# Loading the first row tile of x in two halves from the Activation queue, with its completion semaphores

A Trainium2 kernel in raw Bass, reviewed for correctness before it was run.

## The reference

~~~python
import math
import jax, jax.numpy as jnp
from jax import lax
import numpy as np
D_MODEL = 1024
BATCH = 1
SEQ = 256
DEPTH = 2
CHUNK = 64
N_MIXERS = 2
N_HEADS_A = 16
HEAD_DIM_A = D_MODEL // N_HEADS_A
LEFT_CHUNKS = 8
BAND = (LEFT_CHUNKS + 1) * CHUNK
REL_CLIP = 128
N_HEADS_B = 16
HEAD_DIM_B = D_MODEL // N_HEADS_B
SB_BLOCK = 128
D_FF = 2816
ALPHA = (2.0 * DEPTH) ** 0.25
BETA = (8.0 * DEPTH) ** -0.25
LN_EPS = 1e-5
N_A_LAYERS = (DEPTH + N_MIXERS - 1) // N_MIXERS
N_B_LAYERS = DEPTH // N_MIXERS
kernel_name = "hybrid_chunked_relbias_stickbreaking_macaron_deepnorm"
def layer_norm(x, g, b):
    xf = x.astype(jnp.float32)
    mu = jnp.mean(xf, axis=-1, keepdims=True)
    var = jnp.mean(jnp.square(xf - mu), axis=-1, keepdims=True)
    y = (xf - mu) * lax.rsqrt(var + LN_EPS)
    return (y * g.astype(jnp.float32) + b.astype(jnp.float32)).astype(x.dtype)
def swiglu(x, w_gate, w_up, w_down):
    return (jax.nn.silu(x @ w_gate) * (x @ w_up)) @ w_down
def rel_bias_band(rel_table):
    i = np.arange(CHUNK)[:, None]
    j = np.arange(BAND)[None, :]
    rel = (np.clip(i - j + LEFT_CHUNKS * CHUNK, -REL_CLIP, REL_CLIP) + REL_CLIP).astype(np.int32)
    return jnp.transpose(rel_table[rel], (2, 0, 1))
def chunked_rel_attention(x, w_qkv, w_o, rel_table):
    B, S, _ = x.shape
    n_chunks = S // CHUNK
    qkv = (x @ w_qkv).reshape(B, S, 3, N_HEADS_A, HEAD_DIM_A)
    q, k, v = qkv[:, :, 0], qkv[:, :, 1], qkv[:, :, 2]
    pad = LEFT_CHUNKS * CHUNK
    k_pad = jnp.pad(k, ((0, 0), (pad, 0), (0, 0), (0, 0)))
    v_pad = jnp.pad(v, ((0, 0), (pad, 0), (0, 0), (0, 0)))
    bias = rel_bias_band(rel_table).astype(jnp.float32)
    key_offset = jnp.arange(BAND) - pad
    scale = HEAD_DIM_A ** -0.5
    def one_chunk(c):
        start = c * CHUNK
        q_c = lax.dynamic_slice_in_dim(q, start, CHUNK, axis=1)
        k_c = lax.dynamic_slice_in_dim(k_pad, start, BAND, axis=1)
        v_c = lax.dynamic_slice_in_dim(v_pad, start, BAND, axis=1)
        s = jnp.einsum('bqhd,bkhd->bhqk', q_c, k_c,
                       preferred_element_type=jnp.float32) * scale + bias
        valid = (start + key_offset) >= 0
        s = jnp.where(valid[None, None, None, :], s, -jnp.inf)
        p = jax.nn.softmax(s, axis=-1).astype(v_c.dtype)
        return jnp.einsum('bhqk,bkhd->bqhd', p, v_c)
    out = lax.map(one_chunk, jnp.arange(n_chunks))
    out = jnp.transpose(out, (1, 0, 2, 3, 4)).reshape(B, S, D_MODEL)
    return out @ w_o
def stick_breaking_attention(x, w_qkv, w_o):
    B, S, _ = x.shape
    qkv = (x @ w_qkv).reshape(B, S, 3, N_HEADS_B, HEAD_DIM_B)
    q, k, v = qkv[:, :, 0], qkv[:, :, 1], qkv[:, :, 2]
    scale = HEAD_DIM_B ** -0.5
    outs = []
    for blk in range(S // SB_BLOCK):
        q0 = blk * SB_BLOCK
        kv_len = q0 + SB_BLOCK
        q_b = q[:, q0:kv_len]
        k_b = k[:, :kv_len]
        v_b = v[:, :kv_len]
        z = jnp.einsum('bqhd,bkhd->bhqk', q_b, k_b,
                       preferred_element_type=jnp.float32) * scale
        t_pos = q0 + jnp.arange(SB_BLOCK)[:, None]
        s_pos = jnp.arange(kv_len)[None, :]
        causal = s_pos < t_pos
        log_beta = jnp.where(causal, jax.nn.log_sigmoid(z), -jnp.inf)
        log_1m_beta = jnp.where(causal, jax.nn.log_sigmoid(-z), 0.0)
        stick = lax.cumsum(log_1m_beta, axis=log_1m_beta.ndim - 1, reverse=True) - log_1m_beta
        a = jnp.exp(log_beta + stick).astype(v_b.dtype)
        outs.append(jnp.einsum('bhqk,bkhd->bqhd', a, v_b))
    out = jnp.concatenate(outs, axis=1).reshape(B, S, D_MODEL)
    return out @ w_o
def setup_inputs(seed: int = 0) -> dict:
    key = jax.random.key(seed)
    ks = jax.random.split(key, 16)
    d_sc = D_MODEL ** -0.5
    f_sc = D_FF ** -0.5
    x = jax.random.normal(ks[0], (BATCH, SEQ, D_MODEL), jnp.float32)
    def qkv_weights(k, n):
        kq, kk, kv = jax.random.split(k, 3)
        wq = jax.random.normal(kq, (n, D_MODEL, D_MODEL), jnp.float32) * d_sc
        wk = jax.random.normal(kk, (n, D_MODEL, D_MODEL), jnp.float32) * d_sc
        wv = jax.random.normal(kv, (n, D_MODEL, D_MODEL), jnp.float32) * (d_sc * BETA)
        return jnp.concatenate([wq, wk, wv], axis=-1)
    w_qkv_a = qkv_weights(ks[1], N_A_LAYERS)
    w_o_a = jax.random.normal(ks[2], (N_A_LAYERS, D_MODEL, D_MODEL), jnp.float32) * (d_sc * BETA)
    rel_bias = jax.random.normal(ks[3], (2 * REL_CLIP + 1, N_HEADS_A), jnp.float32) * 0.5
    w_qkv_b = qkv_weights(ks[4], N_B_LAYERS)
    w_o_b = jax.random.normal(ks[5], (N_B_LAYERS, D_MODEL, D_MODEL), jnp.float32) * (d_sc * BETA)
    ffn_w_gate = jax.random.normal(ks[6], (DEPTH, 2, D_MODEL, D_FF), jnp.float32) * d_sc
    ffn_w_up = jax.random.normal(ks[7], (DEPTH, 2, D_MODEL, D_FF), jnp.float32) * d_sc
    ffn_w_down = jax.random.normal(ks[8], (DEPTH, 2, D_FF, D_MODEL), jnp.float32) * (f_sc * BETA)
    ln_g = 1.0 + 0.02 * jax.random.normal(ks[9], (DEPTH, 3, D_MODEL), jnp.float32)
    ln_b = 0.02 * jax.random.normal(ks[10], (DEPTH, 3, D_MODEL), jnp.float32)
    return {"x": x, "w_qkv_a": w_qkv_a, "w_o_a": w_o_a, "rel_bias": rel_bias,
            "w_qkv_b": w_qkv_b, "w_o_b": w_o_b, "ffn_w_gate": ffn_w_gate,
            "ffn_w_up": ffn_w_up, "ffn_w_down": ffn_w_down, "ln_g": ln_g, "ln_b": ln_b}
def reference(x, w_qkv_a, w_o_a, rel_bias, w_qkv_b, w_o_b, ffn_w_gate, ffn_w_up,
              ffn_w_down, ln_g, ln_b):
    for i in range(DEPTH):
        h = swiglu(x, ffn_w_gate[i, 0], ffn_w_up[i, 0], ffn_w_down[i, 0])
        x = layer_norm(ALPHA * x + 0.5 * h, ln_g[i, 0], ln_b[i, 0])
        j = i // N_MIXERS
        if i % N_MIXERS == 0:
            y = chunked_rel_attention(x, w_qkv_a[j], w_o_a[j], rel_bias)
        else:
            y = stick_breaking_attention(x, w_qkv_b[j], w_o_b[j])
        x = layer_norm(ALPHA * x + y, ln_g[i, 1], ln_b[i, 1])
        h = swiglu(x, ffn_w_gate[i, 1], ffn_w_up[i, 1], ffn_w_down[i, 1])
        x = layer_norm(ALPHA * x + 0.5 * h, ln_g[i, 2], ln_b[i, 2])
    return x
_drawn_inputs = setup_inputs
def setup_inputs(seed=0):
    import zlib
    import numpy as np
    out = dict(_drawn_inputs(seed))
    spreads = {}
    factors = {'rel_bias': 4.443}
    for name, (base, spread) in spreads.items():
        noise = np.random.default_rng([zlib.crc32(name.encode()), seed]).standard_normal(out[name].shape)
        drawn = base * np.exp(spread * noise) if base else spread * noise
        out[name] = __import__('jax').numpy.asarray(drawn.astype(out[name].dtype))
    for name, factor in factors.items():
        out[name] = (out[name] * factor).astype(out[name].dtype)
    return out
~~~

## The kernel before

This version failed with a semaphore race:

~~~text
SemaphoreRace: PE (I-582) waits for semaphore $111 x_loaded0 >= 16, which can be met by Activation (I-4462) (incremented it to 16) and also by Activation (I-4463) (incremented it to 32): on hardware the wait may pass after either.
~~~

Parts that the change does not touch are left out, as marked.

~~~python
from contextlib import ExitStack
import concourse.bass as bass
from concourse import mybir
F32 = mybir.dt.float32
F32R = mybir.dt.float32r
ALU = mybir.AluOpType
ACT = mybir.ActivationFunctionType
AX_X = mybir.AxisListType.X
P = 128
SEQ, D, FF, HEADS, HD = 256, 1024, 2816, 16, 64
DEPTH = 2
ROWS = SEQ // P
KD = D // P
KF = FF // P
HALF = D // 2
CHUNK_F = 256
CHUNKS = FF // CHUNK_F
CLIP = 128
ATT_CHUNK = 64
GROUP = 4
GROUPS = HEADS // GROUP
PAIRS = HEADS // 2
SCALE = HD ** -0.5
ALPHA = (2.0 * DEPTH) ** 0.25
EPS = 1e-5
MASKED = 1e30
EARLY = [(0, 0, 1), (0, 1, 2), (0, 2, 3), (0, 3, 4), (1, 0, 2), (1, 2, 4)]
TURN_BETWEEN = [(6, 0), (7, 1)]
TURN_BETWEEN_MIX = [(3, 0), (5, 1)]
HELD = 3
RAW = 4
SPLIT = 5
UNITS_FFN = 2 * CHUNKS + KF // 2
UNITS_MIX = 4 * GROUPS
FFN_UNIT = [0, UNITS_FFN + UNITS_MIX, 2 * UNITS_FFN + UNITS_MIX, 3 * UNITS_FFN + 2 * UNITS_MIX]
MIX_UNIT = [UNITS_FFN, 3 * UNITS_FFN + UNITS_MIX]
UNITS = 4 * UNITS_FFN + 2 * UNITS_MIX
FFN_NORM = [0, 2, 3, 5]
MIX_NORM = [1, 4]
PIECES = [(0, 2), (2, 4), (4, 8)]
PARTS = len(PIECES)
NORMS = 3 * DEPTH
NORM_UNIT = [MIX_UNIT[0], FFN_UNIT[1], FFN_UNIT[2], MIX_UNIT[1], FFN_UNIT[3], UNITS]
NORM_SCALE = [(2 * ALPHA, 4 * EPS), (ALPHA, EPS), (2 * ALPHA, 4 * EPS)] * DEPTH
FFN_SLOTS = [j % 4 for j in range(24)] + [4, 0, 1, 2, 3, 0, 4, 2, 3]
MIX_SLOTS = [0, 1, 4, 2, 3] + [4, 0, 1, 2, 3] * 2 + [4]
SLOT = (FFN_SLOTS + MIX_SLOTS + FFN_SLOTS) * DEPTH
# ... lines 48 to 50 left out
MIX_ORDER = ([("v", 0), ("v", 1), ("q", 0), ("k", 0), ("q", 1), ("k", 1)]
             + [(what, g) for g in range(2, GROUPS) for what in "vqk"] + [("o", g) for g in range(GROUPS)])
BLOCKS = [("v", 0, 0), ("v", 1, 0), ("v", 0, 1), ("v", 1, 1)]
# ... lines 54 to 57 left out
FIRST_BLOCKS = 7
AHEAD = [(6, 7), (8, 9), (10, 11), (12, 13), (14, None), (15, 16), (None, 17), (None, None)]
KEYS = 384
SPANS = [(256, 384), (0, 256)]
DIAG = 128
def build(nc, x_in, w_qkv, w_o, rel_bias, w_gate, w_up, w_down, ln_g, ln_b, table, out):
    with ExitStack() as ctx:
        def sb(name, shape, dt=F32):
            return ctx.enter_context(nc.sbuf_tensor(name, shape, dt))
        def sem(name):
            return ctx.enter_context(nc.semaphore(name))
# ... lines 69 to 110 left out
        psum = ctx.enter_context(nc.psum_tensor("psum", [P, 8, 512], F32))
        GU = [[psum[:, 0, :], psum[:, 1, :]], [psum[:, 2, :], psum[:, 3, :]]]
        TURN = psum[:, 4, :]
        Y = [[psum[:, 5, :], psum[:, 6, :]], [psum[:, 7, :], psum[:, 3, :]]]
# ... lines 115 to 117 left out
        SCORES = psum[:, 0:2, 0:KEYS]
        HEADOUT = psum[:, 4, 0:SEQ]
# ... lines 120 to 124 left out
        early_hi, early_lo = sem("early_hi"), sem("early_lo")
        x_loaded = [sem(f"x_loaded{i}") for i in range(3)]
        norm_loaded = sem("norm_loaded")
        xT_psum, xT_hi_done, xT_lo_done = sem("xT_psum"), sem("xT_hi_done"), sem("xT_lo_done")
# ... lines 129 to 175 left out
        def _(sp):
            def slot_free(n):
                sp.wait_ge(lo_done, n - RAW + 1)
            def load_gate_up(f, c, n, slot, wait):
                for kh in range(2):
# ... lines 181 to 184 left out
                    for w, at in ((w_gate, 0), (w_up, CHUNK_F)):
                        src = w[f // 2, f % 2, kh * HALF:(kh + 1) * HALF, bass.ds(c * CHUNK_F, CHUNK_F)]
                        sp.dma_start(dst[:, :, at:at + CHUNK_F],
                                     src.rearrange("(k p) n -> p k n", p=P)).then_inc(raw_loaded[s], 16)
            def load_first():
                for n in range(2):
                    for load in range(2):
                        k = 2 * load
                        for w, at in ((w_gate, 0), (w_up, CHUNK_F)):
                            src = w[0, 0, (4 * n + k) * P:(4 * n + k + 2) * P, 0:CHUNK_F]
                            sp.dma_start(as_gu(raw[n])[:, k:k + 2, at:at + CHUNK_F],
                                         src.rearrange("(k p) n -> p k n", p=P)
                                         ).then_inc((early_loaded[n], raw_loaded[n])[load], 16)
                sp.dma_start(x[:, 1, :], x_in[0, P:SEQ, :]).then_inc(x_loaded[2], 16)
            def load_rows(w, k0, n):
                s = n % RAW
# ... lines 201 to 218 left out
            def load_mixer(m):
                for u in range(UNITS_MIX):
# ... lines 221 to 228 left out
                    for kh in range(2):
                        src = w_qkv[m][kh * HALF:(kh + 1) * HALF, at:at + GROUP * HD]
                        sp.dma_start(as_qkv(raw[s])[:, kh * 4:kh * 4 + 4, :],
                                     src.rearrange("(k p) n -> p k n", p=P)).then_inc(raw_loaded[s], 16)
# ... lines 233 to 236 left out
            for r in range(ROWS):
                for half in range(2):
                    sp.wait_ge(x_ready, ((NORMS - 1) * ROWS + r) * PARTS + 2 + half)
                    rows, cols = slice(r * P, (r + 1) * P), slice(half * HALF, (half + 1) * HALF)
                    sp.dma_start(out[0, rows, cols], x[:, r, cols]).then_inc(stored, 16)
            sp.wait_ge(stored, 2 * 16 * ROWS)
        @block.tensor
        def _(pe):
            def unit_ready(n):
                pe.wait_ge(lo_done, n + 1)
            def transpose_x(t, r, pieces):
                for piece in pieces:
                    if t == 0:
                        pe.wait_ge(x_loaded[piece // 2 if r == 0 else 2], 16)
                    else:
                        pe.wait_ge(x_ready, ((t - 1) * ROWS + r) * PARTS + piece + 1)
# ... lines 253 to 269 left out
            def gate_up(r, par, slot, n, release, t=None, between=()):
                for kh in range(2):
# ... lines 272 to 274 left out
                    for k in range(4):
# ... lines 276 to 281 left out
                        if t is not None:
                            xT_ready(t, r, kk)
                        rows = slice(r * P, (r + 1) * P)
                        last = three(GU[par][r], (xT_hi[:, kk, rows], xT_lo[:, kk, rows]),
                                     (as_gu(w_hi[s])[:, k, :], as_gu(w_lo[s])[:, k, :]), kk == 0, kk == KD - 1)
# ... lines 287 to 302 left out
            def half_block(r, half, d, n, count, ready=None):
                s = SLOT[n]
                rows, cols = slice(r * P, (r + 1) * P), slice(half * HALF, (half + 1) * HALF)
                for kk in range(2):
                    k = 2 * d + kk
                    if ready:
                        ready(kk)
                    last = three(Y[r][half], (hT_hi[:, k, rows], hT_lo[:, k, rows]),
                                 (as_rows(w_hi[s])[:, kk, cols], as_rows(w_lo[s])[:, kk, cols]),
                                 k == 0, k == 2 * count - 1)
                return last
# ... lines 314 to 348 left out
            def proj_block(m, i, t=None, between=()):
# ... lines 350 to 356 left out
                acc = PROJ(i)
                part = slice(b * P, (b + 1) * P)
                for k in range(KD):
                    for at, piece in between:
# ... lines 361 to 383 left out
            def scores(m, pp):
                g, p = pp // 2, pp % 2
                pe.wait_ge(proj_copied, m * len(BLOCKS) + BLOCKS.index(("k", g, p)) + 1)
                if m * PAIRS + pp > 0:
                    pe.wait_ge(probsT_done, m * PAIRS + pp)
                q, k = qT[g % 2], kT[g % 2]
                for h in range(2):
                    part = slice(h * HD, (h + 1) * HD)
                    for r, (a, b) in enumerate(SPANS):
                        last = pe.matmul(SCORES[:, h, a:b], q[part, p, r * P:(r + 1) * P], k[part, p, 0:b - a],
                                         start=True, stop=True)
                last.then_inc(scores_done, 1)
            def turn_probs(m, pp):
                pe.wait_ge(probs_ready, m * PAIRS + pp + 1)
                pr = probs[pp % 2]
                for h in range(2):
                    for to, at in ((0, 2 * P), (P, 0), (2 * P, P)):
                        last = pe.transpose(SCORES[:, h, to:to + P], pr[:, h, at:at + P], ident[:])
                last.then_inc(probsT_psum, 1)
            def head_out(m, pp):
                g, p = pp // 2, pp % 2
                pe.wait_ge(probsT_done, m * PAIRS + pp + 1)
                if m * PAIRS + pp > 0:
                    pe.wait_ge(headout_lo, m * PAIRS + pp)
                for h in range(2):
                    acc = HEADOUT[h * HD:(h + 1) * HD, :]
                    cols = slice((2 * p + h) * HD, (2 * p + h + 1) * HD)
                    pe.matmul(acc, v[g % 2][:, 0, cols], probsT[:, h, 0:2 * P], start=True, stop=False)
                    last = pe.matmul(acc[:, P:2 * P], v[g % 2][:, 1, cols], probsT[:, h, 2 * P:3 * P],
                                     start=False, stop=True)
                last.then_inc(headout_done, 1)
            def mixer_matmul(m, t, finish):
                proj_block(m, 0, t)
                proj_block(m, 1, t, TURN_BETWEEN_MIX)
                transpose_x(t, 1, (2,))
                proj_block(m, 2, t)
                for i in range(3, FIRST_BLOCKS):
                    proj_block(m, i)
                for pp in range(PAIRS):
                    scores(m, pp)
                    todo, turn = fillers(pp)
                    for j, block in enumerate(todo):
                        if j == turn:
                            turn_probs(m, pp)
                        if block[0] == "o":
                            out_half(m, *block[1:])
                        else:
                            proj_block(m, BLOCKS.index(block))
                    head_out(m, pp)
                last_g = GROUPS - 1
                out_half(m, last_g - 1, 0, 1)
                for half in range(2):
                    out_half(m, last_g, 0, half)
                for half in range(2):
                    out_half(m, last_g - 1, 1, half)
                out_half(m, last_g, 1, 0)
                finish((0, 1))
                out_half(m, last_g, 1, 1)
                finish((2,))
            def relative_table():
                pe.wait_ge(tab_loaded, 48)
                pe.wait_ge(const_ready, 3)
                pe.matmul(Y[1][0][0:HEADS, 0:P], tab[:, 0, :], ident[:], start=True, stop=True)
                pe.matmul(Y[1][0][0:HEADS, P:2 * P], tab[:, 1, :], ident[:], start=True, stop=True)
                pe.matmul(Y[1][0][0:HEADS, 2 * P:3 * P], tab[0:1, 2, :], ones[:], start=True,
                          stop=True).then_inc(tab_psum, 1)
            pe.wait_ge(const_ready, 2)
            transpose_x(0, 0, range(PARTS))
            for m in range(DEPTH):
                t = 3 * m
                ffn_matmul(2 * m, t, lambda pieces: transpose_x(t + 1, 0, pieces))
                mixer_matmul(m, t + 1, lambda pieces: transpose_x(t + 2, 0, pieces))
                ffn_matmul(2 * m + 1, t + 2,
                           lambda pieces: transpose_x(t + 3, 0, pieces) if m < DEPTH - 1 else None)
        @block.scalar
        def _(act):
            def load_table(function):
                act.activation(unread[:], power[:], function)
            def hi_part(n, raw_slot, count, slot, before):
                act.wait_ge(raw_loaded[raw_slot], count * 32)
                if before is not None:
                    act.wait_ge(unit_used, before + 1)
                act.activation(w_hi[slot][:], raw[raw_slot][:], ACT.Copy).then_inc(hi_done, 1)
            def hi_unit(n):
                if n < UNITS:
                    hi_part(n, n % RAW, n // RAW + 1, SLOT[n], former(n))
            def hi_early(parts):
                for n, a, b in parts:
                    if a % 2 == 0:
                        act.wait_ge((early_loaded[n], raw_loaded[n])[a // 2], 32)
                    act.activation(as_gu(w_hi[n])[:, a:b, :], as_gu(raw[n])[:, a:b, :],
                                   ACT.Copy).then_inc(early_hi if b < 4 else hi_done, 1)
            def silu(f, c, r, par, again=True):
                idx = c * 2 + (f * CHUNKS * ROWS + r)
                if r == 0:
                    act.wait_ge(gu_done, c + (f * CHUNKS + 1))
                else:
                    act.wait_ge(unit_used, c * 2 + (FFN_UNIT[f] + 2))
                if r == 0 and again:
                    act.wait_ge(hidden_done, idx - 1)
                act.activation(gate_act[:, r, :], GU[par][r][:, 0:CHUNK_F], ACT.Silu).then_inc(silu_done, 1)
            def hT_hi_part(f, c):
                act.wait_ge(hT_psum, c + (f * CHUNKS + 1))
                act.activation(hT_hi[:, bass.ds(c * 2, 2), :], TURN.rearrange("p (k n) -> p k n", k=2),
                               ACT.Copy).then_inc(hT_hi_done, 1)
            def xT_hi_part(t, r, pieces=range(PARTS)):
                for piece in pieces:
                    a, b = PIECES[piece]
                    act.wait_ge(xT_psum, (ROWS * t + r) * PARTS + piece + 1)
                    act.activation(xT_hi[:, a:b, r * P:(r + 1) * P],
                                   XT(piece).rearrange("p (k n) -> p k n", n=P), ACT.Copy).then_inc(xT_hi_done, 1)
            def ffn_scalar(f, t):
                n0 = FFN_UNIT[f]
                xT_hi_part(t, 1)
                hi_unit(n0 + 2)
                silu(f, 0, 0, 0, again=False)
                if f == 0:
                    relative_table()
                hi_unit(n0 + 3)
                with act.Fori(0, CHUNKS // 2) as i:
                    for cc in (1, 2):
                        c = i * 2 + cc
                        silu(f, c - 1, 1, (cc - 1) % 2)
                        for kh in range(2):
                            j = 2 * cc + 2 + kh
                            n = n0 + j
                            hi_part(i * 4 + n, n % RAW, i + (n // RAW + 1), j % 4, i * 4 + (n - 4))
                        silu(f, c, 0, cc % 2)
                        hT_hi_part(f, c - 1)
                silu(f, CHUNKS - 1, 1, 0)
                n0 += 2 * CHUNKS
                hi_unit(n0 + 2)
                hT_hi_part(f, CHUNKS - 1)
                for d in range(3, KF // 2 + 2):
                    hi_unit(n0 + d)
            def copy_proj(m, i):
                what, g, b = BLOCKS[i]
                wait_block(act, m, i)
                if g >= 2:
                    act.wait_ge(headout_done, m * PAIRS + 2 * (g - 1))
                dst = {"v": v, "q": qT, "k": kT}[what][g % 2]
                act.activation(dst[:, b, :], PROJ(i), ACT.Copy,
                               scale=1.0 if what != "q" else -SCALE if m % 2 == 0 else SCALE
                               ).then_inc(proj_copied, 1)
            def exps(m, pp):
                par = pp % 2
                for h in range(2):
                    for r, (a, b) in enumerate(SPANS):
                        j = 2 * h + r
                        act.wait_ge(biased_done, 4 * pp + j + 1)
                        act.activation(probs[par][:, h, a:b], probs[par][:, h, a:b], ACT.Exp,
                                       bias=neg_top[:, par, j:j + 1], scale=-1.0,
                                       accum_out=total[:, par, j:j + 1]).then_inc(exp_done, 1)
            def sigmoids(m, pp):
                act.wait_ge(scores_done, m * PAIRS + pp + 1)
                if pp >= 2:
                    act.wait_ge(probsT_psum, m * PAIRS + pp - 1)
                act.activation(probs[pp % 2][:], SCORES, ACT.Sigmoid).then_inc(sigmoid_done, 1)
                if pp >= 1:
                    act.wait_ge(probs_ready, m * PAIRS + pp)
                act.activation(stick[:], SCORES, ACT.Sigmoid, scale=-1.0).then_inc(sigmoid_done, 1)
            def probsT_copy(m, pp):
                act.wait_ge(probsT_psum, m * PAIRS + pp + 1)
                if m * PAIRS + pp > 0:
                    act.wait_ge(headout_done, m * PAIRS + pp)
                act.activation(probsT[:], SCORES, ACT.Copy).then_inc(probsT_done, 1)
            def headout_hi_part(m, pp):
                act.wait_ge(headout_done, m * PAIRS + pp + 1)
                act.activation(hT_hi[:, pp, :], HEADOUT, ACT.Copy).then_inc(headout_hi, 1)
            def mixer_scalar(m, t):
                n0 = MIX_UNIT[m]
                weights = exps if m % 2 == 0 else sigmoids
                hi_unit(n0 + 2)
                copy_proj(m, 0)
                xT_hi_part(t, 1, (0, 1))
                copy_proj(m, 1)
                xT_hi_part(t, 1, (2,))
                hi_unit(n0 + 3)
                load_table(ACT.Exp if m % 2 == 0 else ACT.Sigmoid)
                copy_proj(m, 2)
                copy_proj(m, 3)
                hi_unit(n0 + 4)
                for i in range(4, FIRST_BLOCKS):
                    copy_proj(m, i)
                hi_unit(n0 + 5)
                for pp in range(PAIRS):
                    blocks = [BLOCKS.index(todo) for todo in fillers(pp)[0] if todo[0] != "o"]
                    during, after = AHEAD[pp]
                    weights(m, pp)
                    for j, i in enumerate(blocks[0:2]):
                        copy_proj(m, i)
                        if j == 0 and during:
                            hi_unit(n0 + during)
                    probsT_copy(m, pp)
                    if after:
                        hi_unit(n0 + after)
                    for i in blocks[2:]:
                        copy_proj(m, i)
                    headout_hi_part(m, pp)
                load_table(ACT.Silu)
            def relative_table():
                act.wait_ge(tab_psum, 1)
                act.activation(tab_row[:], Y[1][0][0:HEADS, 0:3 * P], ACT.Copy, scale=-1.0).then_inc(tab_copied, 1)
            for cols in (slice(0, HALF), slice(HALF, D)):
                act.dma_start(x[:, 0, cols], x_in[0, 0:P, cols]).then_inc(x_loaded[0], 16)
            act.wait_ge(const_ready, 1)
            load_table(ACT.Silu)
            xT_hi_part(0, 0, (0, 1))
            hi_early(EARLY[0:2])
            xT_hi_part(0, 0, (2,))
            hi_early(EARLY[2:])
            for m in range(DEPTH):
                ffn_scalar(2 * m, 3 * m)
                xT_hi_part(3 * m + 1, 0)
                mixer_scalar(m, 3 * m + 1)
                xT_hi_part(3 * m + 2, 0)
                ffn_scalar(2 * m + 1, 3 * m + 2)
                if m < DEPTH - 1:
                    xT_hi_part(3 * m + 3, 0)
        @block.vector
        def _(dve):
            def lo_part(n, raw_slot, slot):
                dve.wait_ge(hi_done, n + 1)
                dve.tensor_tensor(w_lo[slot][:], raw[raw_slot][:], w_hi[slot][:], ALU.subtract).then_inc(lo_done, 1)
            def lo_unit(n):
                if n < UNITS:
                    lo_part(n, n % RAW, SLOT[n])
            def lo_early(parts):
                for n, a, b in parts:
                    early_wait(dve, 4 * n + a, early_hi, hi_done)
                    dve.tensor_tensor(as_gu(w_lo[n])[:, a:b, :], as_gu(raw[n])[:, a:b, :], as_gu(w_hi[n])[:, a:b, :],
                                      ALU.subtract).then_inc(early_lo if b < 4 else lo_done, 1)
            def hidden_rows(f, c, r, par, first=False):
                idx = c * 2 + (f * CHUNKS * ROWS + r)
                dve.wait_ge(silu_done, idx + 1)
                if not first:
                    dve.wait_ge(hT_psum, c + f * CHUNKS)
                dve.tensor_tensor(hidden[:, r, :], GU[par][r][:, CHUNK_F:], gate_act[:, r, :],
                                  ALU.mult).then_inc(hidden_done, 1)
            def hT_lo_part(f, c):
                dve.wait_ge(hT_hi_done, c + (f * CHUNKS + 1))
                dve.tensor_tensor(hT_lo[:, bass.ds(c * 2, 2), :], TURN.rearrange("p (k n) -> p k n", k=2),
                                  hT_hi[:, bass.ds(c * 2, 2), :], ALU.subtract).then_inc(hT_lo_done, 1)
            def xT_lo_part(t, r, pieces=range(PARTS)):
                for piece in pieces:
                    a, b = PIECES[piece]
                    dve.wait_ge(xT_hi_done, (ROWS * t + r) * PARTS + piece + 1)
                    dst = (slice(None), slice(a, b), slice(r * P, (r + 1) * P))
                    dve.tensor_tensor(xT_lo[dst], XT(piece).rearrange("p (k n) -> p k n", n=P), xT_hi[dst],
                                      ALU.subtract).then_inc(xT_lo_done, 1)
            def norm(l, r, split_too=False):
                scale, eps = NORM_SCALE[l]
                at = ROWS * l + r
                halves = [slice(half * HALF, (half + 1) * HALF) for half in range(2)]
                for half, cols in enumerate(halves):
                    if r == 1 and half == 1:
                        dve.wait_ge(unit_used, NORM_UNIT[l])
                    else:
                        dve.wait_ge(y_done, 3 * l + 2 * r + half + 1)
                    dve.scalar_tensor_tensor(x[:, r, cols], x[:, r, cols], scale, Y[r][half],
                                             ALU.mult, ALU.add).then_inc(resid_done, 1)
                    dve.wait_ge(resid_done, 2 * at + half + 1)
                    dve.bn_stats(stats[:, half, :], x[:, r, cols]).then_inc(stats_done, 1)
                    if half == 0 and split_too:
                        xT_lo_part(l + 1, 0, (2,))
                dve.wait_ge(stats_done, 2 * at + 2)
                dve.bn_aggr(mean_var[:], stats[:].rearrange("p a b -> p (a b)")).then_inc(mean_done, 1)
                dve.wait_ge(mean_done, at + 1)
                dve.tensor_scalar(var_eps[:], mean_var[:, 1:2], eps, None, ALU.add).then_inc(eps_done, 1)
                dve.wait_ge(norm_loaded, 32 * (l + 1))
                pieces = [slice(a * P, b * P) for a, b in PIECES]
                def gained(piece):
                    cols = pieces[piece]
                    dve.scalar_tensor_tensor(x[:, r, cols], x[:, r, cols], mean_var[:, 0:1], gain[:, cols],
                                             ALU.subtract, ALU.mult).then_inc(gained_done, 1)
                def finished(piece):
                    cols = pieces[piece]
                    if piece == 0:
                        dve.wait_ge(rstd_done, at + 1)
                    dve.wait_ge(gained_done, PARTS * at + piece + 1)
                    dve.scalar_tensor_tensor(x[:, r, cols], x[:, r, cols], rstd[:, 0:1], shift[:, cols],
                                             ALU.mult, ALU.add).then_inc(x_ready, 1)
                gained(0)
                gained(1)
                finished(0)
                finished(1)
                gained(2)
                if split_too:
                    xT_lo_part(l + 1, r, (0,))
                finished(2)
                if split_too:
                    xT_lo_part(l + 1, r, (1, 2))
            def ffn_vector(f, t):
                n0 = FFN_UNIT[f]
                if t > 0:
                    norm(t - 1, 1, split_too=True)
                else:
                    xT_lo_part(0, 1)
                lo_unit(n0 + 2)
                hidden_rows(f, 0, 0, 0, first=True)
                lo_unit(n0 + 3)
                with dve.Fori(0, CHUNKS // 2) as i:
                    for cc in (1, 2):
                        c = i * 2 + cc
                        hidden_rows(f, c - 1, 1, (cc - 1) % 2, first=True)
                        j = 2 * cc + 2
                        lo_part(i * 4 + (n0 + j), (n0 + j) % RAW, j % 4)
                        hidden_rows(f, c, 0, cc % 2)
                        lo_part(i * 4 + (n0 + j + 1), (n0 + j + 1) % RAW, (j + 1) % 4)
                        hT_lo_part(f, c - 1)
                hidden_rows(f, CHUNKS - 1, 1, 0)
                n0 += 2 * CHUNKS
                lo_unit(n0 + 2)
                hT_lo_part(f, CHUNKS - 1)
                for d in range(3, KF // 2 + 2):
                    lo_unit(n0 + d)
                norm(FFN_NORM[f], 0)
            def soften(m, pp):
                par = pp % 2
                dve.wait_ge(scores_done, m * PAIRS + pp + 1)
                dve.wait_ge(rel_loaded[par], 32 * (pp // 2 + 1))
                if pp >= 2:
                    dve.wait_ge(probsT_psum, pp - 1)
                    dve.wait_ge(exp_done, 4 * (pp - 1))
                for h in range(2):
                    for r, (a, b) in enumerate(SPANS):
                        j = 2 * h + r
                        dve.tensor_tensor_reduce(probs[par][:, h, a:b], SCORES[:, h, a:b],
                                                 rel[par][:, h, 0:b - a][:, ::-1], 1.0, 3.0e38, ALU.add, ALU.min,
                                                 neg_top[:, par, j:j + 1]).then_inc(biased_done, 1)
            def normalise(m, pp):
                par = pp % 2
                dve.wait_ge(exp_done, 4 * (pp + 1))
                dve.reciprocal(inv_total[:, par, :], total[:, par, :]).then_inc(inv_done, 1)
                dve.wait_ge(inv_done, pp + 1)
                for h in range(2):
                    for r, (a, b) in enumerate(SPANS):
                        j = 2 * h + r
                        last = dve.tensor_scalar(probs[par][:, h, a:b], probs[par][:, h, a:b],
                                                 inv_total[:, par, j:j + 1], None, ALU.mult)
                last.then_inc(probs_ready, 1)
            def sticks(m, pp):
                dve.wait_ge(masked_done, 2 * pp + 2)
                for h in range(2):
                    dve.tensor_tensor_scan(stick[:, h, ::-1], stick[:, h, ::-1], restart[:, ::-1], 1.0,
                                           ALU.mult, ALU.max).then_inc(stick_done, 1)
            def break_sticks(m, pp):
                dve.wait_ge(stick_done, 2 * pp + 2)
                dve.tensor_tensor(probs[pp % 2][:, :, 0:KEYS - 1], probs[pp % 2][:, :, 0:KEYS - 1],
                                  stick[:, :, 1:KEYS], ALU.mult).then_inc(probs_ready, 1)
            def headout_lo_part(m, pp):
                dve.wait_ge(headout_hi, m * PAIRS + pp + 1)
                dve.tensor_tensor(hT_lo[:, pp, :], HEADOUT, hT_hi[:, pp, :],
                                  ALU.subtract).then_inc(headout_lo, 1)
            def mixer_vector(m, t):
                n0 = MIX_UNIT[m]
                norm(t - 1, 1, split_too=True)
                for n in range(n0 + 2, n0 + 5):
                    lo_unit(n)
                before = 5
                for pp in range(PAIRS):
                    if m % 2 == 0:
                        soften(m, pp)
                    if before and pp < PAIRS - 1:
                        lo_unit(n0 + before)
                    if m % 2 == 0:
                        normalise(m, pp)
                    else:
                        sticks(m, pp)
                        break_sticks(m, pp)
                    during = AHEAD[pp][0] if pp < PAIRS - 1 else before
                    if during:
                        lo_unit(n0 + during)
                    headout_lo_part(m, pp)
                    before = AHEAD[pp][1]
                norm(t, 0)
            xT_lo_part(0, 0, (0, 1))
            lo_early(EARLY[0:2])
            xT_lo_part(0, 0, (2,))
            lo_early(EARLY[2:])
            for m in range(DEPTH):
                ffn_vector(2 * m, 3 * m)
                xT_lo_part(3 * m + 1, 0, (0, 1))
                mixer_vector(m, 3 * m + 1)
                xT_lo_part(3 * m + 2, 0, (0, 1))
                ffn_vector(2 * m + 1, 3 * m + 2)
                if m < DEPTH - 1:
                    xT_lo_part(3 * m + 3, 0, (0, 1))
            norm(NORMS - 1, 1)
        @block.gpsimd
        def _(pool):
            def load_norm(l):
                for dst, src in ((gain, ln_g), (shift, ln_b)):
                    row = src[l // 3, l % 3:l % 3 + 1, :]
                    pool.dma_start(dst[:], row.to_broadcast([P, D])).then_inc(norm_loaded, 16)
            def norm(l, r):
                at = ROWS * l + r
                pool.wait_ge(eps_done, at + 1)
                pool.tensor_tensor(rstd[:], var_eps[:], power[:], ALU.pow).then_inc(rstd_done, 1)
            def load_rel(pp):
                for row, col in ((0, ATT_CHUNK), (ATT_CHUNK, 0)):
                    src = bass.AP(tensor=table.tensor, offset=2 * pp * 3 * P + 1 + row + col,
                                  ap=[[1, ATT_CHUNK], [3 * P, 2], [1, 2 * P - col]])
                    pool.dma_start(rel[pp % 2][row:row + ATT_CHUNK, :, col:], src).then_inc(rel_loaded[pp % 2], 16)
            pool.memset(power[:], -0.5).then_inc(const_ready, 1)
# ... lines 789 to 825 left out
def kernel(x, w_qkv_a, w_o_a, rel_bias, w_qkv_b, w_o_b, ffn_w_gate, ffn_w_up, ffn_w_down, ln_g, ln_b):
# ... lines 827 to 833 left out
    t = {name[3:]: nc.dram_tensor(name, a.shape, F32, kind="ExternalInput").ap() for name, a in arrays.items()}
    table = nc.dram_tensor("bias_by_distance", (HEADS, 3 * P), F32, kind="Internal").ap()
    out = nc.dram_tensor("out", (1, SEQ, D), F32, kind="ExternalOutput").ap()
# ... lines 837 to 840 left out
~~~

## The change

The first 128 rows of `x` are fetched in two column halves so that TensorE can start transposing the first half while the second is still arriving. Each half's DMA reports on its own entry of `x_loaded`, and the second row tile, loaded by the sync engine, reports on the third. The transposes pick the entry that covers the columns they read, so each wait names exactly one transfer.

~~~diff
--- before.py
+++ after.py
@@ -583,10 +583,11 @@
                 load_table(ACT.Silu)
             def relative_table():
                 act.wait_ge(tab_psum, 1)
                 act.activation(tab_row[:], Y[1][0][0:HEADS, 0:3 * P], ACT.Copy, scale=-1.0).then_inc(tab_copied, 1)
-            for cols in (slice(0, HALF), slice(HALF, D)):
-                act.dma_start(x[:, 0, cols], x_in[0, 0:P, cols]).then_inc(x_loaded[0], 16)
+            for half in range(2):
+                cols = slice(half * HALF, (half + 1) * HALF)
+                act.dma_start(x[:, 0, cols], x_in[0, 0:P, cols]).then_inc(x_loaded[half], 16)
             act.wait_ge(const_ready, 1)
             load_table(ACT.Silu)
             xT_hi_part(0, 0, (0, 1))
             hi_early(EARLY[0:2])
~~~

## The check

The check is the build for the chip, then a run in the instruction-level simulator with its race detector on. The run must end, and the outputs must be finite and agree with the reference within bounds. The ways it can end:

A. it passes
B. a data race: two accesses to the same memory (SBUF, PSUM or DRAM) that nothing orders, a PSUM bank conflict among them
C. a semaphore race: a wait that different increments can meet, or an increment or clear that is not ordered with a wait and can change what the wait sees
D. deadlock or hang: instructions wait on each other for ever, whether the build finds the cycle, the simulator stops, or the run times out
E. NaN or inf turns up in an output or on the way
F. wrong values: finite, but they differ from the reference by more than the check allows
G. a read of memory that was never written or still holds another tile's data, or an access out of bounds
H. the build refuses the kernel: no space, an operand or instruction that the hardware rules do not allow, or a check of the builder such as low-precision accumulation
I. the chip stops the program with an error

## The review, before the run

**Semaphores of the first load.** Three transfers fill `x`. Activation issues columns 0–511 of row tile 0 with `.then_inc(x_loaded[half], 16)` at half 0, then columns 512–1023 at half 1. SP issues row tile 1 on `x_loaded[2]`. Each of the three semaphores therefore receives one increment of 16.

PE waits with `pe.wait_ge(x_loaded[piece // 2 if r == 0 else 2], 16)`. `PIECES` is `[(0, 2), (2, 4), (4, 8)]`, so pieces 0 and 1 cover columns 0–255 and 256–511 and wait on entry 0. Piece 2 covers columns 512–1023 and waits on entry 1. Each wait matches the half that its transpose reads.

In the version before, two transfers in flight shared entry 0, so 16 did not say which half had landed. Entry 1 also received no increment in the code shown, so piece 2 would have waited for ever. Both faults go with this change. The Trainium skill's page "DMA: Bandwidth & Descriptors" asks for one semaphore per transfer in flight, which now holds here.

**Other users of x.** DVE never waits on `x_loaded`. Its first access is `norm(0, 0)`, after `xT_lo_part(0, 0, …)` and `xT_lo_part(0, 1)`. Those wait on `xT_hi_done`, which follows `xT_psum`, which follows the PE waits. All three pieces of both rows are covered, so both halves are ordered before the in-place write. The final store waits for `x_ready` at `… * PARTS + 2 + half`; two finished pieces are 512 columns, so this is right.

**Start-up cycle.** Activation issues both DMAs before any wait. PE needs `const_ready` 2 and the loads, then transposes pieces 0, 1 and 2. Activation copies pieces 0 and 1, splits two early parts, copies piece 2, then splits the rest. DVE follows the same order. The early loads wait only for SP transfers that have no predecessor. No cycle is visible.

**Early weights.** `load_first` gives 2 × 16 to each of `early_loaded[n]` and `raw_loaded[n]`, and `hi_early` waits for 32 on the right one, since `a // 2` is 0 or 1. Only the part ending at 4 increments `hi_done`, once per unit. `raw_loaded` is then 32 after the first use, as `count * 32` expects.

**Unit counts.** One FFN has 33 units and a mixer 16; the starts are 0, 33, 49, 82, 115 and 131, with 164 in all. `SLOT` has 2 × (33 + 16 + 33) = 164 entries. The FFN loop converts units 4–23, and the tail converts 24–34, the last two belonging to the next stage. In the mixer, Activation and DVE both take units 6–17 in the same order from `AHEAD`.

**Norms.** `y_done` supplies three increments per norm, and the fourth half uses `unit_used` at 33, 49, 82, 115, 131 and 164. `x_ready` rises by three per row. The split of piece 2 inside the row 1 norm follows `finish((2,))`, whose transposes wait for `x_ready` of row 0, which the row 0 norm has already raised, so DVE is not waiting on itself.

**Attention buffers.** `probs` reuse waits for `probsT_psum` two pairs back. `neg_top` reuse waits for `exp_done`. `stick` reuse waits for `probs_ready`. The sign convention is consistent: q is scaled by `-SCALE`, the table by -1, and the minimum gives the negated row maximum.

**Shapes and numerics.** The two slices equal the earlier ones, and the change touches no arithmetic.

**Least trust.** The earlier run was rejected over the first x wait, so its report vouches for nothing later. The `XT` banks and the waits inside `transpose_x`, `early_wait` and `fillers` are not shown. A bank shared by a PE transpose and an Activation read would appear there. Nothing in the visible counts suggests it.

Chances: A 0.80, B 0.06, C 0.04, D 0.04, E 0.01, F 0.03, G 0.01, H 0.01, I 0.00.

Forecast: A

## The result

The version passed the check.

## Why

The change settles one thing: which transfer lets PE start on row tile 0. The run of the version before decides the cause. Its tool message names `x_loaded0 >= 16`, met by two Activation instructions that raise it to 16 and to 32. The diff alters only the semaphore of those two DMAs, and the version then passes.

**Row tile 0 of x.** Activation now issues the halves with `.then_inc(x_loaded[half], 16)`. PE waits with `pe.wait_ge(x_loaded[piece // 2 if r == 0 else 2], 16)`. Pieces 0, 1 and 2 give entries 0, 0 and 1. With `PIECES = [(0, 2), (2, 4), (4, 8)]` they read columns 0–255, 256–511 and 512–1023. The first two lie in the half that reports on entry 0, the third in the half that reports on entry 1. Each entry rises once, so 16 has one meaning.

The version before put both halves on entry 0, and no line shown raised entry 1. Piece 2 would then have waited on a semaphore that stays at 0; the earlier report stopped at entry 0, so that hang is not run. Raising the wait on entry 0 to 32 alone would have removed the reported race but not the wait of piece 2 (not run).

A small slip would be a new split such as (0, 2), (2, 6), (6, 8). Piece 1 would read columns 512–767 under entry 0, while the second half might still be landing. The index `piece // 2` relies on the second border not lying past column 512 (not run).

**The first write to x.** `norm(0, 0)` rewrites row tile 0 in place. DVE reaches it after `xT_lo_part(0, 0, …)`, which waits for `xT_hi_done`. Activation raises that after `act.wait_ge(xT_psum, …)`, behind PE's waits on entries 0 and 1. So both loads precede the write, although DVE has no wait on `x_loaded`.

**Semaphores that two DMAs still share.** `raw_loaded` is awaited at `count * 32`, `norm_loaded` at `32 * (l + 1)` and `rel_loaded` at `32 * (pp // 2 + 1)`. Each wait asks for both transfers of one use, so it does not matter which lands first. This relies on the next use not being issued before both transfers of the present use have landed. For `raw` the line is `sp.wait_ge(lo_done, n - RAW + 1)` in `slot_free`, whose calls are among the lines left out; DVE's `lo_done` follows `hi_done`, which follows Activation's wait. An earlier prefetch could let the next use's increments help meet the present wait (not run).

**Head outputs in bank 4.** The two heads write partitions 0–63 and 64–127, hence different quadrants. The `start=True` of the second head does not clear the accumulation state of the first, and the `start=False` matmul adds to the columns its own head began.

The evidence does not give the margin of the numeric agreement, nor how near any other ordering is to failing. The pass covers the lines left out, such as `early_wait`, `fillers` and the body of `transpose_x`, without showing why they hold.

## On a chip

The Trainium skill's page "DMA: Bandwidth & Descriptors" states that a DMA's full count of 16 means all of its data has landed, so the changed waits should hold on a chip as well (not run). The page "ScalarE: Activation LUTs" says that functions such as exp and sigmoid are table approximations with an error budget; whether the simulator reproduces that error is not shown, so the numeric margin on a chip is open.

## The review in hindsight

The forecast was right. The deciding step was to evaluate the index for each piece: "pieces 0 and 1 cover columns 0–255 and 256–511 and wait on entry 0. Piece 2 covers columns 512–1023 and waits on entry 1." That compares the columns read with the columns each DMA writes, which a mere count of increments would not have done.

The review also saw that the version before held a second fault behind the reported one: "Entry 1 also received no increment in the code shown, so piece 2 would have waited for ever." It then checked that the one edit removes both.

One gap is real but harmless. The review accepted shared semaphores for the early weights and for `raw_loaded` by matching totals. It did not say what keeps the next use's increments from arriving before the wait on the present use. The line `sp.wait_ge(lo_done, n - RAW + 1)` answers that for `raw`, provided the callers left out run it before each reload, and the question is of the same kind as the fault just mended. `norm_loaded` and `rel_loaded` were not discussed at all.

## What to carry to other kernels

When a load is split so that compute can start early, give each part its own semaphore. Then evaluate the wait's index for every consumer, and compare the range it reads with the range that part writes. Where two transfers in flight share a semaphore, check that the wait asks for their full sum and that no later transfer on it can start before both have landed. After a reported race is mended, look for a wait that the same mistake had left with no increment, since the first report can hide it.
